# A change to a kernel

A Trainium2 kernel in raw Bass. Each change is traced through the code before it is run; then its result is given, and at the end why.

## The inputs

From the reference program:

~~~python
D_MODEL = 1024
BATCH = 1
SEQ = 512
DEPTH = 1
DEC_BATCH = 1
DEC_SEQ = 512
PAST_LEN = 128
MEM_LEN = 256
MLA_HEADS = 8
QK_NOPE_DIM = 64
QK_ROPE_DIM = 32
V_HEAD_DIM = 64
Q_LORA_RANK = 384
KV_LORA_RANK = 256
MLA_WIDTH = MLA_HEADS * V_HEAD_DIM
FNET_GROUPS = 4
FNET_GROUP_DIM = 128
FNET_WIDTH = FNET_GROUPS * FNET_GROUP_DIM
MIX_WIDTH = MLA_WIDTH + FNET_WIDTH
IN_WIDTH = Q_LORA_RANK + KV_LORA_RANK + QK_ROPE_DIM + FNET_WIDTH
XATTN_HEADS = 4
XATTN_HEAD_DIM = D_MODEL // XATTN_HEADS
D_FF = -(-8 * D_MODEL // (3 * 256)) * 256
ROPE_BASE = 10000.0
Q_BLOCK = 128
NORM_EPS = 1e-6
kernel_name = "hymba_mla_fnet_memory_encoder"
_drawn_inputs = setup_inputs
def setup_inputs(seed: int = 0) -> dict:
    key = jax.random.key(seed)
    ks = jax.random.split(key, 24)
    f32 = jnp.float32
    def w(k, shape, fan_in):
        return jax.random.normal(k, shape, f32) * (fan_in ** -0.5)
    def gain(k, shape):
        return 1.0 + 0.01 * jax.random.normal(k, shape, f32)
    L = DEPTH
    return {
        "x_prompt": jax.random.normal(ks[0], (BATCH, SEQ, D_MODEL), f32),
        "x_sample": jax.random.normal(ks[1], (DEC_BATCH, DEC_SEQ, D_MODEL), f32),
        "mem_prompt": jax.random.normal(ks[2], (BATCH, MEM_LEN, D_MODEL), f32),
        "mem_sample": jax.random.normal(ks[3], (DEC_BATCH, MEM_LEN, D_MODEL), f32),
        "ln_mix_g": gain(ks[4], (L, D_MODEL)),
        "w_in": w(ks[5], (L, D_MODEL, IN_WIDTH), D_MODEL),
        "q_norm_g": gain(ks[6], (L, Q_LORA_RANK)),
        "w_uq": w(ks[7], (L, Q_LORA_RANK, MLA_HEADS * (QK_NOPE_DIM + QK_ROPE_DIM)), Q_LORA_RANK),
        "kv_norm_g": gain(ks[8], (L, KV_LORA_RANK)),
        "w_ukv": w(ks[9], (L, KV_LORA_RANK, MLA_HEADS * (QK_NOPE_DIM + V_HEAD_DIM)), KV_LORA_RANK),
        "w_fnet": w(ks[10], (L, FNET_GROUPS, FNET_GROUP_DIM, FNET_GROUP_DIM), FNET_GROUP_DIM),
        "w_out": w(ks[11], (L, MIX_WIDTH, D_MODEL), MIX_WIDTH),
        "ln_x_g": gain(ks[12], (L, D_MODEL)),
        "mem_norm_g": gain(ks[13], (L, D_MODEL)),
        "w_xq": w(ks[14], (L, D_MODEL, D_MODEL), D_MODEL),
        "w_xkv": w(ks[15], (L, D_MODEL, 2 * D_MODEL), D_MODEL),
        "w_xo": w(ks[16], (L, D_MODEL, D_MODEL), D_MODEL),
        "ln_ffn_g": gain(ks[17], (L, D_MODEL)),
        "w_gate_up": w(ks[18], (L, D_MODEL, 2 * D_FF), D_MODEL),
        "w_down": w(ks[19], (L, D_FF, D_MODEL), D_FF),
        "final_norm_g": gain(ks[20], (D_MODEL,)),
    }
def setup_inputs(seed=0):
    import zlib
    import numpy as np
    out = dict(_drawn_inputs(seed))
    spreads = {}
    factors = {'ln_mix_g': 8.0,
     'q_norm_g': 8.0,
     'kv_norm_g': 8.0,
     'ln_x_g': 8.0,
     'mem_norm_g': 8.0,
     'ln_ffn_g': 8.0,
     'final_norm_g': 5.908}
    for name, (base, spread) in spreads.items():
        noise = np.random.default_rng([zlib.crc32(name.encode()), seed]).standard_normal(out[name].shape)
        drawn = base * np.exp(spread * noise) if base else spread * noise
        out[name] = __import__('jax').numpy.asarray(drawn.astype(out[name].dtype))
    for name, factor in factors.items():
        out[name] = (out[name] * factor).astype(out[name].dtype)
    return out
~~~

## The kernel

This version passes the check below. Parts that the changes do not touch are left out, as marked.

~~~python
from contextlib import ExitStack
import numpy as np
import concourse.bass as bass
from concourse import mybir
F32 = mybir.dt.float32
F32R = mybir.dt.float32r
ALU = mybir.AluOpType
ACT = mybir.ActivationFunctionType
AX = mybir.AxisListType
ds = bass.ds
P = 128
BANK = 512
BANKS = 8
RING = 6
EPS = 1e-6
class Count:
    def __init__(self, sem, per, bias=0):
        self.sem, self.per, self.bias = sem, per, bias
    def at(self, g, n):
        return self.bias + g * self.per + n
# ... lines 21 to 37 left out
def build(nc, x, mem, tables, ln_pair, w_in, q_norm_g, w_uq, kv_norm_g, w_ukv, w_fnet, w_out, ln_x_g,
          mem_norm_g, w_xq, w_xkv, w_xo, w_gate_up, w_down, final_norm_g, y):
    G, S, D = x.shape
    M = mem.shape[1]
# ... lines 42 to 47 left out
    DQ = w_uq.shape[1] // HEADS
# ... lines 49 to 54 left out
    T = S // P
    MT = M // P
    KD = D // P
# ... lines 58 to 62 left out
    FT = FF // P
    CHUNKS = FT // 2
# ... lines 65 to 69 left out
    TEN = {}
# ... lines 71 to 84 left out
    for name, count, product in order:
        TEN[name] = tenancies
        tenancies += count
        if product:
            weight, nk, col, n = product
# ... lines 90 to 93 left out
            tiles += [weight[k * P:(k + 1) * P, col:col + n] for k in rows]
            pass_end[len(tiles) - 1] = tenancies
# ... lines 96 to 104 stand in the diff
    AT = {qp: v for v, qp in enumerate(VISITS)}
    NV = len(VISITS)
    SUM_OF = {"P5": 0, "P6": 1, "P7": 2, "P3": 3}
    DOWN = ("P1", "P2", "P3", "P5", "P6", "P7", "P4")
    NW2 = len(DOWN) * CHUNKS
    SCRATCH = {"P1": 0, "P2": 1, "P4": 2, "P5": 3, "P6": 4, "P7": 5, "P3": 6}
    a_mem = nc.dram_tensor("a_mem", [len(DOWN), CHUNKS, P, S], F32).ap()
    x_mem = nc.dram_tensor("x_mem", [G * T, P, D], F32).ap()
    ctx = ExitStack()
    with ctx:
        nc_base = (nc.sbuf_base + 63) // 64 * 64
        K = 1024
        def at(name, kb, shape, dt=F32):
            return nc.alloc_sbuf_tensor_at(name, shape, dt, offset=nc_base + int(kb * K))
        def sem(name):
            return ctx.enter_context(nc.semaphore(name))
        x_res = at("x_res", 0, [P, G * T, D])
        w_hi = at("w_hi", 32, [P, RING, BANK], F32R)
        w_lo = at("w_lo", 44, [P, RING, BANK], F32R)
        w_raw = at("w_raw", 56, [P, RING, BANK])
        ident = at("ident", 68, [P, P])
# ... lines 126 to 185 left out
        PLACE = {"P1": (70, 78), "P6": (86, 94), "P5": (102, 110), "P7": (118, 126), "P2": (134, 142),
                 "P3": (150, 174), "P4": (158, 166)}
        h_hi = {p: at(f"h_hi_{p}", kb[0], [P, 4, S], F32R) for p, kb in PLACE.items()}
        h_lo = {p: at(f"h_lo_{p}", kb[1], [P, 4, S], F32R) for p, kb in PLACE.items()}
        hf = at("hf", 0, [P, 4, 4, S])
        down_sum = at("down_sum", 0, [P, 4, S])
        act_t = at("act_t", 8, [P, 4, S])
        gate = at("gate", 24, [P, 4, S])
# ... lines 194 to 197 left out
        p1 = at("p1", 198, [P, AHEAD, S])
        gain3 = at("gain3", 154, [P, D])
        junk3 = at("junk3", 178, [P, D])
        h3_tok = at("h3_tok", 118, [P, T, D])
        wd = at("wd", 70, [P, 4 * CHUNKS, BANK])
# ... lines 203 to 205 left out
        y_gain = at("y_gain", 174, [P, D])
        ps = ctx.enter_context(nc.psum_tensor("ps", [P, BANKS, BANK], F32))
# ... lines 208 to 215 left out
        raw_full = [Count(sem(f"raw_full{s}"), NW // RING * 16) for s in range(RING)]
        w_hi_done = Count(sem("w_hi_done"), NW)
        w_ready = Count(sem("w_ready"), NW, RING)
        w_used = Count(sem("w_used"), NW - len(pass_end))
        psum_full = Count(sem("psum_full"), tenancies, 8)
        psum_free = Count(sem("psum_free"), tenancies, 1)
# ... lines 222 to 235 left out
        ffn_gain_in = sem("ffn_gain_in")
# ... lines 237 to 239 left out
        h_ready = Count(sem("h_ready"), 2 * T + MT, T)
# ... lines 241 to 276 left out
        spilled = [sem(f"spilled{b}") for b in range(G)]
        x_back = [sem(f"x_back{b}") for b in range(G)]
        y_gain_in = sem("y_gain_in")
        gu_in = [sem(f"gu_in{r}") for r in range(2)]
# ... lines 281 to 290 stand in the diff
        u2_done = sem("u2_done")
# ... lines 292 to 295 left out
        c11_silu = sem("c11_silu")
        silu_done = sem("silu_done")
        c11_mult = sem("c11_mult")
        mult_done = sem("mult_done")
# ... lines 300 to 307 stand in the diff
        x11_done = sem("x11_done")
# ... lines 309 to 340 left out
                eng.wait_ge(w_used.sem, w_used.at(g, w + 1 - sum(e < w for e in pass_end)))
# ... lines 342 to 350 stand in the diff
            return gu_raw[:, q % 2, k:k + 4, f:f + P]
        def slot_tile(ring, n):
            return ring[:, n % RING, :].rearrange("p (k f) -> p k f", k=4)
        def wait_down_used(eng, w):
            i, c = divmod(w, CHUNKS)
            if c < CHUNKS - 1:
                eng.wait_ge(visit_done, NV + i * (CHUNKS - 1) + c + 1)
# ... lines 358 to 368 left out
        XS_BANK = [(TEN["xo0"] + i) % BANKS for i in range(4)]
        XT_BANK = [(TEN["xo0"] + i) % BANKS for i in (4, 5)]
        XO_BANK = [(TEN["xo0"] + i) % BANKS for i in (6, 7)]
        QK_BANK = (0, 7)
        S_BANK = (5, 6, 1, 2)
        TV_BANK = 3
# ... lines 375 to 381 left out
        def _(sp):
# ... lines 383 to 392 left out
            def load_tile(g, w):
                sp.wait_ge(w_ready.sem, w_ready.at(g, w - RING + 1))
                src = tiles[w]
                sp.dma_start(w_raw[:, w % RING, 0:src.shape[1]], src).then_inc(raw_full[w % RING].sem, 16)
            for g in range(G):
# ... lines 398 to 405 left out
                sp.dma_start(m_gain[:], mem_norm_g.partition_broadcast(P)).then_inc(mem_in, 16)
                sp.dma_start(x_gain[:], ln_x_g.partition_broadcast(P)).then_inc(xgain_in, 16)
                for w in range(W["out0"] + 2 * RING, NW):
                    if w == W["xo0"] + RING:
                        sp.wait_ge(xs_full.sem, xs_full.at(g, 2 * XH))
                        sp.dma_start(gain_n[:], ln_pair[g].partition_broadcast(P)).then_inc(gain_n_in, 16)
                    load_tile(g, w)
            sp.wait_ge(psum_full.sem, psum_full.at(G, -2 * T + 1))
            sp.dma_start(gain3[:], ln_pair[1].partition_broadcast(P)).then_inc(ffn_gain_in, 16)
            def first_tile(v):
# ... lines 416 to 425 stand in the diff
                col = (q % 2) * FF + (q // 2) * 2 * P
                sp.dma_start(gu_raw[:, q % 2], w_gate_up[:, col:col + 2 * P].rearrange("(k p) f -> p k f", p=P)
                             ).then_inc(gu_in[q % 2], 16)
            def spill(b):
                for t in range(T):
                    sp.dma_start(x_mem[b * T + t], x_res[:, b * T + t, :]).then_inc(spilled[b], 16)
            def store(c):
                sp.wait_ge(c11_mult, c + 1)
                sp.dma_start(a_mem[SCRATCH["P1"], c], act_t[:, 0, :]).then_inc(stored, 16)
                sp.wait_ge(mult_done, 3 * (c + 1))
                sp.dma_start(a_mem[SCRATCH["P2"], c], act_t[:, 2, :]).then_inc(stored, 16)
                sp.dma_start(a_mem[SCRATCH["P4"], c], act_t[:, 3, :]).then_inc(stored, 16)
                sp.wait_ge(down_summed, 4 * (c + 1))
                for p in ("P5", "P6", "P7", "P3"):
                    sp.dma_start(a_mem[SCRATCH[p], c], down_sum[:, SUM_OF[p], :]).then_inc(stored, 16)
            for v in range(4):
                first_tile(v)
            load_group(0)
            first_tile(4)
# ... lines 445 to 450 stand in the diff
                load_group(q)
                if q % 2 == 1 and q >= 3:
                    store((q - 3) // 2)
            sp.wait_ge(w_ready.sem, w_ready.at(G, AT[NQ - 1, "P3"] + 1))
            def load_a(w):
                i, c = divmod(w, CHUNKS)
                if w >= 4:
# ... lines 458 to 493 stand in the diff
            sp.wait_ge(out_sent, 16 * G * T)
        @block.gpsimd
        def _(pool):
            pool.sem_inc(w_ready.sem, w_ready.bias)
            pool.sem_inc(y_ready.sem, y_ready.bias)
            def sub(out, whole, hi):
                return nc.gpsimd.tensor_tensor(out, whole, hi.bitcast(F32), ALU.subtract)
# ... lines 501 to 582 left out
                    weights_lo(g, name)
# ... lines 584 to 609 stand in the diff
                pool.wait_ge(w_hi_done.sem, w_hi_done.at(G, n + 1))
                sub(w_lo[:, n % RING, :], a_raw[:, w % 4, :], w_hi[:, n % RING, :]).then_inc(w_ready.sem, 1)
# ... lines 612 to 617 stand in the diff
                    pool.wait_ge(u4_t_done, t + 1)
                    nc.gpsimd.tensor_tensor(x_res[:, T + t, BANK:D], x_res[:, T + t, BANK:D], u4_t[:, t, :],
                                            ALU.add).then_inc(x22_half, 1)
                    nc.gpsimd.tensor_tensor(x_res[:, T + t, 0:BANK], x_res[:, T + t, 0:BANK], u2_t[:, t, :],
                                            ALU.add).then_inc(x21_half, 1)
        @block.scalar
        def _(act):
            def copy(out, in_):
                return nc.scalar.activation(out, in_, ACT.Copy)
# ... lines 627 to 651 left out
            def bank(ten, n=BANK):
# ... lines 653 to 719 left out
            for g in range(G):
# ... lines 721 to 828 left out
                for t in range(T):
                    weights_hi(g, "xo0", t, t + 1)
                    square(g, None, x_res[:, g * -T + (T + t), :], junk1[:, t, :], t, D)
# ... lines 832 to 854 stand in the diff
                copy(slot_tile(w_hi, n), visit_source(n)).then_inc(w_hi_done.sem, 1)
            def gate_11(q):
                c = q // 2
# ... lines 858 to 894 stand in the diff
                i, c = divmod(w, CHUNKS)
                wait_slot_free(act, n)
                act.wait_ge(a_in[w % 4], 16 * (w // 4 + 1))
                copy(w_hi[:, n % RING, :], a_raw[:, w % 4, :]).then_inc(w_hi_done.sem, 1)
# ... lines 899 to 909 stand in the diff
                    p1_copy(q)
                if gated and p == "P7" and q > 0:
                    gate_rest(q, 3, c22_done, 0)
                if gated and p == "P3" and q > 0:
                    gate_rest(q, 1, c12_done, 1)
                if gated and p == "P2":
# ... lines 916 to 932 left out
            for w in range(NW2):
                i, c = divmod(w, CHUNKS)
                if c == CHUNKS - 1 and DOWN[i] in ("P1", "P5"):
                    for t in range(T):
                        act.wait_ge(tile_full, T * i + t + 1)
                        if i == 0:
# ... lines 939 to 946 stand in the diff
                    last_root(t, t)
                if w + 3 < NW2:
# ... lines 949 to 954 left out
        def _(dve):
# ... lines 956 to 959 left out
            def sub(out, whole, hi):
                return nc.vector.tensor_tensor(out, whole, hi.bitcast(F32), ALU.subtract)
            def bank(ten, n=BANK):
# ... lines 963 to 965 left out
            def lo_out(g, n, ten, out, in_, hi):
                dve.wait_ge(hi_done.sem, hi_done.at(g, n + 1))
                sub(out, in_, hi).then_inc(psum_free.sem, 1)
            def invert(g, batch, cols, start=0):
                dve.wait_ge(stds.sem, stds.at(g, batch + 1))
                nc.vector.reciprocal(rstd[:, start:start + cols], std[:, start:start + cols]).then_inc(rstds.sem, 1)
                dve.wait_ge(rstds.sem, rstds.at(g, batch + 1))
            def normed(out, src, col, gain):
                return nc.vector.scalar_tensor_tensor(out=out, in0=src, scalar=rstd[:, col:col + 1], in1=gain,
                                                      op0=ALU.mult, op1=ALU.mult)
# ... lines 976 to 1060 left out
            for g in range(G):
# ... lines 1062 to 1214 left out
                invert(g, 3, T)
                for t in range(T):
# ... lines 1217 to 1233 stand in the diff
                a12, a22 = (gu_raw[:, q % 2, 4:8, j * P:(j + 1) * P] for j in range(2))
# ... lines 1235 to 1237 left out
                nc.vector.tensor_tensor(s2, s1, a11, ALU.subtract).then_inc(w_summed, 1)
# ... lines 1239 to 1271 stand in the diff
                nc.vector.tensor_tensor(u2[:], ps[:, BANK_Y, :], p1[:, q % AHEAD, :], ALU.add).then_inc(u2_done, 1)
            def add_u4(q):
                dve.wait_ge(visit_done, AT[q, "P5"] + 1)
                dve.wait_ge(u2_done, q + 1)
                nc.vector.tensor_tensor(u4[:], ps[:, BANK_Z, :], u2[:], ALU.add).then_inc(u4_done, 1)
            def quarter(q, p, i, u, uses, bank_p, done):
                c = q // 2
# ... lines 1279 to 1290 stand in the diff
                dve.wait_ge(done, q + 1)
                dve.wait_ge(silu_done, 3 * c + n + 1)
                nc.vector.tensor_tensor(act_t[:, i, :], act_t[:, i, :], gate[:, i, :],
                                        ALU.mult).then_inc(mult_done, 1)
            def gated_11(q):
                c = q // 2
                dve.wait_ge(visit_done, AT[q, "P2"] + 1)
                dve.wait_ge(c11_silu, c + 1)
# ... lines 1299 to 1310 stand in the diff
                nc.vector.tensor_tensor(s1, a21, a22, ALU.add).then_inc(down_summed, 1)
                nc.vector.tensor_tensor(s3, a11, a21, ALU.subtract).then_inc(down_summed, 1)
                dve.wait_ge(down_summed, 4 * c + 2)
                nc.vector.tensor_tensor(s2, s1, a11, ALU.subtract).then_inc(down_summed, 1)
                dve.wait_ge(down_summed, 4 * c + 3)
                nc.vector.tensor_tensor(s4, a12, s2, ALU.subtract).then_inc(down_summed, 1)
            def down_weight(w):
# ... lines 1318 to 1332 stand in the diff
            for q in range(NQ):
                add_u2(q)
                add_u4(q)
                if q == 0:
                    quarter(q, "P3", 1, u4, u4_done, BANK_W, c12_done)
                quarter(q, "P7", 3, u4, u4_done, BANK_V, c22_done)
# ... lines 1339 to 1355 left out
            def last_norm(t):
                dve.wait_ge(stds.sem, stds.at(G, 1 + t + 1))
                nc.vector.reciprocal(rstd[:, t:t + 1], std[:, t:t + 1]).then_inc(rstds.sem, 1)
                dve.wait_ge(rstds.sem, rstds.at(G, 1 + t + 1))
                normed(x_res[:, t, :], x_res[:, t, :], t, y_gain[:]).then_inc(out_ready, 1)
            def down_out(i, t):
# ... lines 1362 to 1372 left out
                if i == 5:
                    dve.wait_ge(x22_half, t + 1)
                    o = x_res[:, T + t, BANK:D]
                    nc.vector.tensor_tensor(o, ps[:, t, :], o, ALU.add).then_inc(x22_done, 1)
                if i == 6:
                    dve.wait_ge(x21_half, t + 1)
                    o = x_res[:, T + t, 0:BANK]
                    nc.vector.tensor_tensor(o, ps[:, t, :], o, ALU.add).then_inc(x21_done, 1)
            dve.wait_ge(y_gain_in, 16)
            for w in range(NW2):
                i, c = divmod(w, CHUNKS)
                if i == 1 and c == CHUNKS - 1:
                    dve.wait_ge(x_back[0], 16 * T)
# ... lines 1386 to 1404 stand in the diff
                down_out(6, t)
                if t >= 1:
                    last_norm(T + t - 1)
            last_norm(2 * T - 1)
        @block.tensor
        def _(pe):
# ... lines 1411 to 1417 left out
            def bank(ten, n=BANK):
# ... lines 1419 to 1421 left out
            def by_tokens(g, name, s_hi, s_lo, count, rows=None, before=None, steps=None):
                nk, n = next((p[1], p[3]) for m, _, p in order if m == name)
                for k in steps or range(nk):
# ... lines 1425 to 1429 left out
                    for t in range(count):
# ... lines 1431 to 1434 left out
                        last = three(bank(TEN[name] + t, n), s_hi[:, r, o], s_lo[:, r, o], w_hi[:, s, 0:n],
# ... lines 1436 to 1440 left out
            def by_features(g, name, m_hi, m_lo, n, split=None, before=None):
                for k in range(KD):
# ... lines 1443 to 1449 left out
                    for f in range(4):
# ... lines 1451 to 1453 left out
                        last = three(bank(TEN[name] + f, n), w_hi[:, s, o], w_lo[:, s, o], m_hi[:, k, 0:n],
# ... lines 1455 to 1459 left out
            def transpose_tokens(g, ten0, h_count, src):
                pe.wait_ge(h_ready.sem, h_ready.at(g, h_count))
                for j in range(2):
                    claim(g, ten0 + j)
                    for i in range(4):
                        o = slice((4 * j + i) * P, (4 * j + i + 1) * P)
                        last = nc.tensor.transpose(ps[:, (ten0 + j) % BANKS, i * P:(i + 1) * P], src[:, o], ident[:])
# ... lines 1467 to 1514 left out
            for g in range(G):
# ... lines 1516 to 1614 left out
                def x_scores(h):
                    if h >= 2:
                        pe.wait_ge(xexps.sem, xexps.at(g, T * (h - 1)))
                    for p in range(2):
                        for t in range(2 * p, 2 * p + 2):
                            for d in range(2):
                                k = 2 * h + d
                                o = slice(t * P, (t + 1) * P)
                                last = three(ps[:, XS_BANK[h % 2 * 2 + p], (t % 2) * M:(t % 2 + 1) * M], qx_hi[:, k, o],
                                             qx_lo[:, k, o], kx_hi[:, k, :], kx_lo[:, k, :], d == 0, d == 1)
                        last.then_inc(xs_full.sem, 1)
                def x_prob_t(h):
                    pe.wait_ge(xprob_ready.sem, xprob_ready.at(g, T * h + T))
                    for b in range(MT):
# ... lines 1629 to 1632 left out
                        for t in range(T):
                            last = nc.tensor.transpose(ps[:, XT_BANK[b], t * P:(t + 1) * P],
                                                       xprob[:, h % 2, t, b * P:(b + 1) * P], ident[:])
                        last.then_inc(xt_full.sem, 1)
                def x_out(h):
                    pe.wait_ge(xt_free.sem, xt_free.at(g, MT * h + MT))
                    for d in range(2):
# ... lines 1640 to 1642 left out
                        for b in range(MT):
                            last = three(ps[:, XO_BANK[d], :], vx_hi[:, b, o], vx_lo[:, b, o], xpt_hi[:, h % 2, b, :],
# ... lines 1645 to 1662 left out
                by_tokens(g, "xo0", act_hi, act_lo, T, before={KD - 2: heads_out})
                by_tokens(g, "xo1", act_hi, act_lo, T)
# ... lines 1665 to 1676 stand in the diff
                        pe.wait_ge(c11_mult, (q - 3) // 2 + 1)
# ... lines 1678 to 1684 stand in the diff
                    if p == "P5":
                        pe.wait_ge(u4_done, q)
                    if p == "P7":
                        pe.wait_ge(c21_done, q)
                    if p == "P3":
                        pe.wait_ge(c12_done, q)
                if p == "P4":
                    pe.wait_ge(c22_done, q + 1)
                s = v % RING
                for k in range(4):
# ... lines 1695 to 1721 stand in the diff
                p = DOWN[i]
                w = i * CHUNKS + c
                n = NV + 2 * w
                first = 4 if p in ("P3", "P6") else 0
                if c == 0:
                    if p == "P1":
                        if t == 0:
                            pe.wait_ge(c11_mult, CHUNKS)
# ... lines 1730 to 1747 left out
                last = three(ps[:, first + t, :], w_hi[:, n % RING, o], w_lo[:, n % RING, o],
# ... lines 1749 to 1767 left out
def kernel(**inputs):
# ... lines 1769 to 1774 left out
    G, S, D = arrays["x"].shape
# ... lines 1776 to 1789 left out
~~~

## The check

Each version is built for the chip and then run in the instruction-level simulator with its race detector on. The run must end, and the outputs must be finite and agree with the reference within bounds. A version can fail by a data race, a semaphore race, a deadlock, NaN or inf, wrong values, a read of memory that it has not written, or a refusal by the build. The simulator fills memory that was never written with NaN and refuses most reads of bytes that still belong to an earlier tile.

## Change 1, to the kernel above

~~~diff
--- before.py
+++ after.py
@@ -96,9 +96,11 @@
     NW = len(tiles)
     assert NW % RING == 0
     NQ = 2 * CHUNKS
-    AHEAD = 3
+    AHEAD = 4
+    EARLY = 2 * AHEAD
+    WD_RING = 8
     FULL_ORDER = ("P1", "P6", "P5", "P7", "P3", "P2", "P4")
-    VISITS = ([(q, "P1") for q in range(AHEAD)] + [(q, "P2") for q in range(AHEAD)]
+    VISITS = ([(q, "P1") for q in range(3)] + [(q, "P2") for q in range(3)] + [(3, "P1"), (3, "P2")]
               + [(0, p) for p in ("P5", "P3", "P6", "P7", "P4")]
               + [(q, p) for q in range(1, AHEAD) for p in ("P6", "P5", "P7", "P3", "P4")]
               + [(q, p) for q in range(AHEAD, NQ) for p in FULL_ORDER])
@@ -281,10 +283,10 @@
         hf_ready = sem("hf_ready")
         b1_full = sem("b1_full")
         b1_copied = sem("b1_copied")
-        t_added = sem("t_added")
+        t_diff = sem("t_diff")
+        t4_diff = sem("t4_diff")
         t_hi = sem("t_hi")
-        t_lo_dve = sem("t_lo_dve")
-        t_lo_pool = sem("t_lo_pool")
+        t_lo = {p: sem(f"t_lo_{p}") for p in ("P5", "P3", "P6", "P7", "P4")}
         w_summed = sem("w_summed")
         visit_done = sem("visit_done")
         p1_copied = sem("p1_copied")
@@ -300,8 +302,11 @@
         down_summed = sem("down_summed")
         stored = sem("stored")
         a_in = [sem(f"a_in{r}") for r in range(4)]
-        wd_in = [sem(f"wd_in{c}") for c in range(CHUNKS)]
-        wd_summed = sem("wd_summed")
+        wd_in = [sem(f"wd_in{r}") for r in range(WD_RING)]
+        b12_diff = sem("b12_diff")
+        b22_diff = sem("b22_diff")
+        b11_diff = sem("b11_diff")
+        b21_diff = sem("b21_diff")
         wd_ready = sem("wd_ready")
         tile_full = sem("tile_full")
         p1_out = sem("p1_out")
@@ -342,9 +347,22 @@
         NORM3 = 0
         BANK_X = (0, 1, 2)
         BANK_Y, BANK_Z, BANK_W, BANK_V = 3, 4, 5, 6
-        B1_BANK = (3, 4, 5, 6, 7, 3, 4, 5)
+        B12_BANK = (3, 4, 5, 6)
+        B22_BANK = (4, 3, 5, 6)
+        def bank_x(q):
+            return 7 if q == 3 else BANK_X[q % 3]
+        DIFFS = {"P5": (1, 1), "P6": (5, 2), "P7": (6, 2)}
+        ROUNDS = {"P5": (1, 2), "P3": (2, 2), "P6": (9, 1), "P7": (13, 1), "P4": (17, 1)}
+        def diff_count(p, k):
+            return DIFFS[p][0] + DIFFS[p][1] * k
+        def round_count(p, k):
+            return ROUNDS[p][0] + ROUNDS[p][1] * k
+        def early_raw(v):
+            return v if v < RING else v - 2
         def visit_source(v):
             q, p = VISITS[v]
+            if v < EARLY:
+                return w_raw[:, early_raw(v), :].rearrange("p (k f) -> p k f", k=4)
             if p in SUM_OF:
                 return w_sum[:, SUM_OF[p], :].rearrange("p (k f) -> p k f", k=4)
             k, f = {"P1": (0, 0), "P2": (4, 0), "P4": (4, P)}[p]
@@ -416,10 +434,11 @@
                 q, p = VISITS[v]
                 k = 0 if p == "P1" else 4
                 col = (q % 2) * FF + (q // 2) * 2 * P
-                sp.wait_ge(w_ready.sem, w_ready.at(G, v - RING + 1))
-                sp.dma_start(w_raw[:, v % RING, :].rearrange("p (k f) -> p k f", k=4),
+                s = early_raw(v)
+                sp.wait_ge(w_ready.sem, w_ready.at(G, (v if v < RING else s + RING) - RING + 1))
+                sp.dma_start(w_raw[:, s, :].rearrange("p (k f) -> p k f", k=4),
                              w_gate_up[k * P:(k + 4) * P, col:col + P].rearrange("(k p) f -> p k f", p=P)
-                             ).then_inc(raw_full[v % RING].sem, 16)
+                             ).then_inc(raw_full[s].sem, 16)
             def load_group(q):
                 if q >= 2:
                     sp.wait_ge(w_ready.sem, w_ready.at(G, AT[q - 2, "P4"] + 1))
@@ -445,6 +464,8 @@
             first_tile(5)
             spill(0)
             load_group(1)
+            first_tile(6)
+            first_tile(7)
             sp.wait_ge(psum_free.sem, psum_free.at(G, 0))
             spill(1)
             for q in range(2, NQ):
@@ -458,36 +479,40 @@
                     sp.wait_ge(w_ready.sem, w_ready.at(G, NV + w - 4 + 1))
                 sp.wait_ge(stored, 16 * 7 * (c + 1))
                 sp.dma_start(a_raw[:, w % 4, :], a_mem[SCRATCH[DOWN[i]], c]).then_inc(a_in[w % 4], 16)
-            WD_ORDER = ("P1", "P2", "P3", "P5")
             FREED = ("P1", "P6", "P5", "P7", "P2", "P3")
             def load_wd(j, c):
                 k, n = ((0, 0), (1, 0), (1, 1), (0, 1))[j]
                 i = j * CHUNKS + c
                 sp.wait_ge(visit_done, AT[NQ - 1, FREED[i // 8]] + 1)
-                if j >= 1:
-                    sp.wait_ge(wd_ready, (j - 1) * CHUNKS + c + 1)
+                if i >= WD_RING:
+                    sp.wait_ge(wd_in[i % WD_RING], i // WD_RING * 16)
                 sp.dma_start(wd[:, i, :], w_down[(2 * c + k) * P:(2 * c + k + 1) * P, n * BANK:(n + 1) * BANK]
-                             ).then_inc(wd_in[c], 16)
+                             ).then_inc(wd_in[i % WD_RING], 16)
+            def load_x(b, t):
+                sp.dma_start(x_res[:, b * T + t, :], x_mem[b * T + t]).then_inc(x_back[b], 16)
             for w in range(4):
                 load_a(w)
                 load_wd(0, w)
-            store(CHUNKS - 1)
             for c in range(4, CHUNKS):
                 load_wd(0, c)
-            sp.wait_ge(visit_done, NV)
-            sp.dma_start(y_gain[:], final_norm_g.partition_broadcast(P)).then_inc(y_gain_in, 16)
-            sp.wait_ge(stored, 16 * 7 * CHUNKS)
-            for w in range(4, NW2):
-                i, c = divmod(w - 4, CHUNKS)
+            for w in range(4, 7):
+                load_a(w)
+            store(CHUNKS - 1)
+            for w in range(7, NW2):
+                i, c = divmod(w - 7, CHUNKS)
                 if i < 3:
                     load_wd(i + 1, c)
                 load_a(w)
-                if i == 1 and c < T:
-                    sp.dma_start(x_res[:, c, :], x_mem[c]).then_inc(x_back[0], 16)
-                if i == 1 and c == T:
-                    sp.wait_ge(mult_done, 3 * CHUNKS)
-                if i == 1 and T < c <= 2 * T:
-                    sp.dma_start(x_res[:, c - 1, :], x_mem[c - 1]).then_inc(x_back[1], 16)
+                if w >= CHUNKS + 7:
+                    if w < CHUNKS + 7 + T:
+                        load_x(0, w - CHUNKS - 7)
+                    if w == CHUNKS + 7 + T:
+                        sp.wait_ge(mult_done, 3 * CHUNKS)
+                    if CHUNKS + 7 + T <= w < CHUNKS + 7 + 2 * T:
+                        load_x(1, w - CHUNKS - 7 - T)
+                if w == 4 * CHUNKS:
+                    sp.wait_ge(visit_done, NV)
+                    sp.dma_start(y_gain[:], final_norm_g.partition_broadcast(P)).then_inc(y_gain_in, 16)
             for i in range(G * T):
                 sp.wait_ge(out_ready, i + 1)
                 sp.dma_start(y[i // T, (i % T) * P:(i % T + 1) * P, :], x_res[:, i, :]).then_inc(out_sent, 16)
@@ -584,26 +609,27 @@
             def visit_lo(n):
                 pool.wait_ge(w_hi_done.sem, w_hi_done.at(G, n + 1))
                 sub(slot_tile(w_lo, n), visit_source(n), slot_tile(w_hi, n)).then_inc(w_ready.sem, 1)
-            def tile_lo(p, k, src, n):
-                pool.wait_ge(t_hi, n)
-                sub(h_lo[p][:, k, :], src, h_hi[p][:, k, :]).then_inc(t_lo_pool, 1)
             pool.wait_ge(spilled[0], 16 * T)
             for f in range(KD):
                 p, k = ("P1", "P2")[f // 4], f % 4
                 pool.wait_ge(psum_free.sem, psum_free.at(G, NORM3 + f + 1))
                 nc.gpsimd.tensor_tensor(hf[:, f // 4, k, :], h_hi[p][:, k, :].bitcast(F32),
                                         h_lo[p][:, k, :].bitcast(F32), ALU.add).then_inc(hf_ready, 1)
-            for n in range(RING, RING + 3):
+                if f == 3:
+                    visit_lo(RING)
+            for n in range(RING + 1, RING + 4):
                 visit_lo(n)
+            pool.wait_ge(hf_ready, KD)
             for k in range(4):
-                tile_lo("P3", k, hf[:, 0, k, :], 4 + k + 1)
-            visit_lo(RING + 3)
+                pool.wait_ge(t_diff, diff_count("P6", k))
+                nc.gpsimd.tensor_tensor(hf[:, 1, k, :], hf[:, 1, k, :], hf[:, 0, k, :],
+                                        ALU.subtract).then_inc(t4_diff, 1)
+            visit_lo(RING + 4)
+            visit_lo(RING + 5)
             for k in range(4):
-                tile_lo("P7", k, hf[:, 2, k, :], 12 + k + 1)
-            visit_lo(RING + 4)
-            for k in range(4):
-                tile_lo("P4", k, hf[:, 1, k, :], 16 + k + 1)
-            for n in range(RING + 5, NV):
+                pool.wait_ge(t_hi, round_count("P4", k))
+                sub(h_lo["P4"][:, k, :], hf[:, 1, k, :], h_hi["P4"][:, k, :]).then_inc(t_lo["P4"], 1)
+            for n in range(RING + 6, NV):
                 visit_lo(n)
             def down_lo(w):
                 n = NV + 2 * w
@@ -612,6 +638,10 @@
             for w in range(NW2):
                 down_lo(w)
                 i, c = divmod(w - 3, CHUNKS)
+                if i == 4:
+                    b21, b22 = wd[:, CHUNKS + c, :], wd[:, 2 * CHUNKS + c, :]
+                    pool.wait_ge(b22_diff, c + 1)
+                    nc.gpsimd.tensor_tensor(b21, b21, b22, ALU.subtract).then_inc(b21_diff, 1)
                 if i == 5 and 2 <= c < 2 + T:
                     t = c - 2
                     pool.wait_ge(x_back[1], 16 * T)
@@ -832,23 +862,30 @@
                 root(g, 4 * T + MT, 0, T)
                 weights_hi(g, "xo0", T, KD)
                 weights_hi(g, "xo1")
-            for f in range(KD):
+            def first_hi(f):
                 p, k = ("P1", "P2")[f // 4], f % 4
                 act.wait_ge(psum_full.sem, psum_full.at(G, NORM3 + f + 1))
                 copy(h_hi[p][:, k, :], ps[:, NORM3 + f, :]).then_inc(hi_done.sem, 1)
+            for f in range(4):
+                first_hi(f)
             act.wait_ge(psum_free.sem, psum_free.at(G, 0))
             for t in range(T):
                 square(G, t, x_res[:, T + t, :], junk3[:], T + t, D)
             root(G, T, T, T)
+            for f in range(4, KD):
+                first_hi(f)
             def p1_copy(q):
                 act.wait_ge(visit_done, AT[q, "P1"] + 1)
                 if q >= AHEAD:
                     act.wait_ge(u2_done, q - AHEAD + 1)
-                copy(p1[:, q % AHEAD, :], ps[:, BANK_X[q % 3], :]).then_inc(p1_copied, 1)
+                copy(p1[:, q % AHEAD, :], ps[:, bank_x(q), :]).then_inc(p1_copied, 1)
             def visit_hi(n):
                 wait_slot_free(act, n)
                 q, p = VISITS[n]
-                if p in SUM_OF:
+                if n < EARLY:
+                    s = early_raw(n)
+                    act.wait_ge(raw_full[s].sem, raw_full[s].at(G, 32))
+                elif p in SUM_OF:
                     act.wait_ge(w_summed, 4 * q + SUM_OF[p] + 1)
                 else:
                     act.wait_ge(gu_in[q % 2], 16 * (q // 2 + 1))
@@ -858,37 +895,40 @@
                 act.wait_ge(visit_done, AT[q, "P2"] + 1)
                 if c >= 1:
                     act.wait_ge(c11_mult, c)
-                nc.scalar.activation(gate[:, 0, :], ps[:, BANK_X[q % 3], :], ACT.Silu).then_inc(c11_silu, 1)
+                nc.scalar.activation(gate[:, 0, :], ps[:, bank_x(q), :], ACT.Silu).then_inc(c11_silu, 1)
             def gate_rest(q, i, done, n):
                 act.wait_ge(done, q + 1)
                 nc.scalar.activation(gate[:, i, :], gate[:, i, :], ACT.Silu).then_inc(silu_done, 1)
-            for q in range(AHEAD):
+            for q in range(3):
                 p1_copy(q)
                 visit_hi(RING + q)
+            def t_round(p, k, src):
+                copy(h_hi[p][:, k, :], src).then_inc(t_hi, 1)
             act.wait_ge(spilled[1], 16 * T)
-            for f in range(4):
-                act.wait_ge(b1_full, f + 1)
-                copy(hf[:, 2, f, :], ps[:, B1_BANK[f], :]).then_inc(b1_copied, 1)
             for k in range(4):
-                act.wait_ge(t_added, k + 1)
-                copy(h_hi["P5"][:, k, :], hf[:, 3, k, :]).then_inc(t_hi, 1)
+                act.wait_ge(b1_full, k + 1)
+                copy(hf[:, 2, k, :], ps[:, B12_BANK[k], :]).then_inc(b1_copied, 1)
+            for k in range(4):
+                act.wait_ge(t_diff, diff_count("P5", k))
+                t_round("P5", k, hf[:, 3, k, :])
                 act.wait_ge(b1_full, 4 + k + 1)
-                copy(hf[:, 0, k, :], ps[:, B1_BANK[4 + k], :]).then_inc(b1_copied, 1)
-            for k in range(4):
-                act.wait_ge(b1_copied, 4 + k + 1)
-                copy(h_hi["P3"][:, k, :], hf[:, 0, k, :]).then_inc(t_hi, 1)
+                t_round("P3", k, ps[:, B22_BANK[k], :])
             visit_hi(RING + 3)
             for k in range(4):
-                act.wait_ge(t_added, 4 + k + 1)
-                copy(h_hi["P6"][:, k, :], hf[:, 3, k, :]).then_inc(t_hi, 1)
-            for k in range(4):
-                act.wait_ge(t_added, 8 + k + 1)
-                copy(h_hi["P7"][:, k, :], hf[:, 2, k, :]).then_inc(t_hi, 1)
+                act.wait_ge(t_diff, diff_count("P6", k))
+                t_round("P6", k, hf[:, 0, k, :])
+            p1_copy(3)
             visit_hi(RING + 4)
             for k in range(4):
-                act.wait_ge(t_added, 12 + k + 1)
-                copy(h_hi["P4"][:, k, :], hf[:, 1, k, :]).then_inc(t_hi, 1)
+                act.wait_ge(t_diff, diff_count("P7", k))
+                t_round("P7", k, hf[:, 2, k, :])
             visit_hi(RING + 5)
+            for k in range(4):
+                act.wait_ge(t4_diff, k + 1)
+                t_round("P4", k, hf[:, 1, k, :])
+            visit_hi(RING + 6)
+            visit_hi(RING + 7)
+            act.wait_ge(t_lo["P5"], 4)
             gate_11(0)
             def down_hi(w):
                 n = NV + 2 * w
@@ -899,11 +939,11 @@
                 if n + 1 - RING < NV:
                     wait_slot_free(act, n + 1)
                 if i < 3:
-                    act.wait_ge(wd_in[c], 16 * (i + 1))
+                    act.wait_ge(wd_in[w % WD_RING], 16 * (w // WD_RING + 1))
                 else:
-                    act.wait_ge(wd_summed, (i - 3) * CHUNKS + c + 1)
+                    act.wait_ge((b12_diff, b22_diff, b11_diff, b21_diff)[i - 3], c + 1)
                 copy(w_hi[:, (n + 1) % RING, :], wd_tile(i, c)).then_inc(w_hi_done.sem, 1)
-            for v in range(RING, NV):
+            for v in range(EARLY, NV):
                 q, p = VISITS[v]
                 gated = q % 2 == 0
                 if p == "P1":
@@ -939,8 +979,8 @@
                             copy(u2_t[:, t, :], ps[:, t, :]).then_inc(p1_out, 1)
                         else:
                             copy(u4_t[:, t, :], ps[:, t, :]).then_inc(p5_out, 1)
-                if i == 5 and 4 <= c < 4 + T:
-                    t = c - 4
+                if i == 5 and 6 <= c < 6 + T:
+                    t = c - 6
                     if t == 0:
                         act.wait_ge(rstds.sem, rstds.at(G, 1))
                     act.wait_ge(x12_done, t + 1)
@@ -1217,17 +1257,10 @@
                     normed(h_tok[:, t, :], x_res[:, g * -T + (T + t), :], t, gain_n[:]).then_inc(h_ready.sem, 1)
                 add_to_x(g, "xo0", 0)
                 add_to_x(g, "xo1", 1)
-            for f in range(KD):
-                p, k = ("P1", "P2")[f // 4], f % 4
-                lo_out(G, f, NORM3 + f, h_lo[p][:, k, :], ps[:, NORM3 + f, :], h_hi[p][:, k, :])
-            dve.wait_ge(ffn_gain_in, 16)
-            invert(G, 0, T, T)
-            for t in range(T):
-                normed(h3_tok[:, t, :], x_res[:, T + t, :], T + t, gain3[:]).then_inc(h_ready.sem, 1)
             def weight_sums(q):
                 dve.wait_ge(gu_in[q % 2], 16 * (q // 2 + 1))
                 if q == 0:
-                    dve.wait_ge(w_ready.sem, w_ready.at(G, RING))
+                    dve.wait_ge(w_ready.sem, w_ready.at(G, 4))
                 else:
                     dve.wait_ge(w_ready.sem, w_ready.at(G, max(AT[q - 1, p] for p in SUM_OF) + 1))
                 a11, a21 = (gu_raw[:, q % 2, 0:4, j * P:(j + 1) * P] for j in range(2))
@@ -1239,33 +1272,49 @@
                 nc.vector.tensor_tensor(s3, a11, a21, ALU.subtract).then_inc(w_summed, 1)
                 dve.wait_ge(w_summed, 4 * q + 2)
                 nc.vector.tensor_tensor(s4, a12, s2, ALU.subtract).then_inc(w_summed, 1)
+            def first_lo(f):
+                p, k = ("P1", "P2")[f // 4], f % 4
+                lo_out(G, f, NORM3 + f, h_lo[p][:, k, :], ps[:, NORM3 + f, :], h_hi[p][:, k, :])
+            for f in range(4):
+                first_lo(f)
             weight_sums(0)
-            def t_low(p, k, src, n):
-                dve.wait_ge(t_hi, n)
-                sub(h_lo[p][:, k, :], src, h_hi[p][:, k, :]).then_inc(t_lo_dve, 1)
+            dve.wait_ge(ffn_gain_in, 16)
+            invert(G, 0, T, T)
+            for t in range(T):
+                normed(h3_tok[:, t, :], x_res[:, T + t, :], T + t, gain3[:]).then_inc(h_ready.sem, 1)
+                if t == 0:
+                    for f in range(4, KD):
+                        first_lo(f)
+            def t_minus(out, whole, part):
+                nc.vector.tensor_tensor(out, whole, part, ALU.subtract).then_inc(t_diff, 1)
+            def t_low(p, k, src):
+                dve.wait_ge(t_hi, round_count(p, k))
+                sub(h_lo[p][:, k, :], src, h_hi[p][:, k, :]).then_inc(t_lo[p], 1)
+            dve.wait_ge(spilled[1], 16 * T)
             for k in range(4):
+                dve.wait_ge(b1_full, k + 1)
+                dve.wait_ge(hf_ready, k + 1)
+                t_minus(hf[:, 3, k, :], ps[:, B12_BANK[k], :], hf[:, 0, k, :])
+            def from_b22(k):
+                b22 = ps[:, B22_BANK[k], :]
+                dve.wait_ge(b1_full, 4 + k + 1)
+                dve.wait_ge(t_diff, diff_count("P5", k))
+                t_minus(hf[:, 0, k, :], b22, hf[:, 3, k, :])
                 dve.wait_ge(b1_copied, k + 1)
-                dve.wait_ge(hf_ready, k + 1)
-                nc.vector.tensor_tensor(hf[:, 3, k, :], hf[:, 2, k, :], hf[:, 0, k, :],
-                                        ALU.subtract).then_inc(t_added, 1)
-                if k >= 1:
-                    t_low("P5", k - 1, hf[:, 3, k - 1, :], k)
-            t_low("P5", 3, hf[:, 3, 3, :], 4)
+                t_minus(hf[:, 2, k, :], b22, hf[:, 2, k, :])
+                t_low("P3", k, b22)
+            from_b22(0)
+            t_low("P5", 0, hf[:, 3, 0, :])
+            t_low("P5", 1, hf[:, 3, 1, :])
+            t_low("P5", 2, hf[:, 3, 2, :])
+            from_b22(1)
+            t_low("P5", 3, hf[:, 3, 3, :])
+            from_b22(2)
+            from_b22(3)
             for k in range(4):
-                dve.wait_ge(b1_copied, 4 + k + 1)
-                dve.wait_ge(t_lo_dve, k + 1)
-                nc.vector.tensor_tensor(hf[:, 3, k, :], hf[:, 0, k, :], hf[:, 3, k, :],
-                                        ALU.subtract).then_inc(t_added, 1)
-                if k >= 1:
-                    t_low("P6", k - 1, hf[:, 3, k - 1, :], 8 + k)
-            t_low("P6", 3, hf[:, 3, 3, :], 12)
+                t_low("P6", k, hf[:, 0, k, :])
             for k in range(4):
-                nc.vector.tensor_tensor(hf[:, 2, k, :], hf[:, 0, k, :], hf[:, 2, k, :],
-                                        ALU.subtract).then_inc(t_added, 1)
-            dve.wait_ge(hf_ready, KD)
-            for k in range(4):
-                nc.vector.tensor_tensor(hf[:, 1, k, :], hf[:, 1, k, :], hf[:, 3, k, :],
-                                        ALU.subtract).then_inc(t_added, 1)
+                t_low("P7", k, hf[:, 2, k, :])
             def add_u2(q):
                 dve.wait_ge(visit_done, AT[q, "P6"] + 1)
                 dve.wait_ge(p1_copied, q + 1)
@@ -1279,12 +1328,12 @@
                 dve.wait_ge(visit_done, AT[q, p] + 1)
                 dve.wait_ge(uses, q + 1)
                 out = gate if q % 2 == 0 else act_t
-                if q % 2 == 0 and c == 0 and i == 3:
-                    dve.wait_ge(t_lo_dve, 8)
+                if q % 2 == 0 and c == 0:
+                    dve.wait_ge(t_lo["P5"], 4)
                 if q % 2 == 1 and c >= 1:
                     dve.wait_ge(stored, 16 * 7 * c)
                 if q % 2 == 1 and c == 0:
-                    dve.wait_ge(t_lo_pool, 12)
+                    dve.wait_ge(t_lo["P4"], 4)
                 nc.vector.tensor_tensor(out[:, i, :], ps[:, bank_p, :], u[:], ALU.add).then_inc(done, 1)
             def gated(q, i, done, n):
                 c = q // 2
@@ -1299,12 +1348,12 @@
                 if c >= 1:
                     dve.wait_ge(stored, 16 * 7 * c)
                 else:
-                    dve.wait_ge(t_lo_pool, 12)
-                nc.vector.tensor_tensor(act_t[:, 0, :], ps[:, BANK_X[q % 3], :], gate[:, 0, :],
+                    dve.wait_ge(t_lo["P4"], 4)
+                nc.vector.tensor_tensor(act_t[:, 0, :], ps[:, bank_x(q), :], gate[:, 0, :],
                                         ALU.mult).then_inc(c11_mult, 1)
             def down_sums(c):
                 if c == 0:
-                    dve.wait_ge(t_lo_pool, 12)
+                    dve.wait_ge(t_lo["P6"], 4)
                 dve.wait_ge(mult_done, 3 * c + 3)
                 s1, s2, s3, s4 = (down_sum[:, i, :] for i in range(4))
                 a11, a21, a12, a22 = (act_t[:, i, :] for i in range(4))
@@ -1318,15 +1367,16 @@
                 n = NV + 2 * w + 1
                 i, c = divmod(w, CHUNKS)
                 b11, b21, b22, b12 = (wd[:, j * CHUNKS + c, :] for j in range(4))
+                if i == 2:
+                    b = 3 * CHUNKS + c
+                    dve.wait_ge(wd_in[b % WD_RING], 16 * (b // WD_RING + 1))
+                    nc.vector.tensor_tensor(b12, b12, b11, ALU.subtract).then_inc(b12_diff, 1)
                 if i == 3:
-                    dve.wait_ge(wd_in[c], 16 * 4)
-                    nc.vector.tensor_tensor(b12, b12, b11, ALU.subtract).then_inc(wd_summed, 1)
+                    dve.wait_ge(b12_diff, c + 1)
+                    nc.vector.tensor_tensor(b22, b22, b12, ALU.subtract).then_inc(b22_diff, 1)
                 if i == 4:
-                    nc.vector.tensor_tensor(b22, b22, b12, ALU.subtract).then_inc(wd_summed, 1)
-                if i == 5:
-                    nc.vector.tensor_tensor(b11, b22, b11, ALU.subtract).then_inc(wd_summed, 1)
-                if i == 6:
-                    nc.vector.tensor_tensor(b21, b21, b22, ALU.subtract).then_inc(wd_summed, 1)
+                    dve.wait_ge(b22_diff, c + 1)
+                    nc.vector.tensor_tensor(b11, b22, b11, ALU.subtract).then_inc(b11_diff, 1)
                 dve.wait_ge(w_hi_done.sem, w_hi_done.at(G, n + 1))
                 sub(w_lo[:, n % RING, :], wd_tile(i, c), w_hi[:, n % RING, :]).then_inc(wd_ready, 1)
             weight_sums(1)
@@ -1386,19 +1436,19 @@
                 if c == CHUNKS - 1 and i in (1, 2, 4, 5):
                     for t in range(T):
                         down_out(i, t)
-                if i == 5 and c < 2:
-                    for t in (2 * c, 2 * c + 1):
+                if i == 5 and c < T:
+                    for t in (c,):
                         dve.wait_ge(p5_out, t + 1)
                         dve.wait_ge(u2_t_done, t + 1)
                         nc.vector.tensor_tensor(u4_t[:, t, :], u4_t[:, t, :], u2_t[:, t, :],
                                                 ALU.add).then_inc(u4_t_done, 1)
-                if i == 5 and 2 <= c < 4:
-                    for t in (2 * c - 4, 2 * c - 3):
+                if i == 5 and 1 <= c < 1 + T:
+                    for t in (c - 1,):
                         dve.wait_ge(u4_t_done, t + 1)
                         o = x_res[:, t, BANK:D]
                         nc.vector.tensor_tensor(o, u4_t[:, t, :], o, ALU.add).then_inc(x12_done, 1)
-                if i == 5 and 6 <= c < 6 + T:
-                    last_norm(c - 6)
+                if i == 6 and c < T:
+                    last_norm(c)
                 if w + 3 < NW2:
                     down_weight(w + 3)
             for t in range(T):
@@ -1665,12 +1715,12 @@
             transpose_features(G, NORM3, 0, h_tok)
             def product(v):
                 q, p = VISITS[v]
-                out = ps[:, {"P1": BANK_X[q % 3], "P2": BANK_X[q % 3], "P6": BANK_Y, "P5": BANK_Z, "P3": BANK_W,
+                out = ps[:, {"P1": bank_x(q), "P2": bank_x(q), "P6": BANK_Y, "P5": BANK_Z, "P3": BANK_W,
                              "P7": BANK_V, "P4": BANK_V}[p], :]
                 pe.wait_ge(w_ready.sem, w_ready.at(G, v + 1))
                 if p == "P1":
-                    if q < 3:
-                        pe.wait_ge(psum_free.sem, psum_free.at(G, NORM3 + q + 1))
+                    if q < AHEAD:
+                        pe.wait_ge(psum_free.sem, psum_free.at(G, NORM3 + bank_x(q) + 1))
                     elif q % 2 == 1:
                         pe.wait_ge(c11_silu, (q - 3) // 2 + 1)
                     else:
@@ -1678,7 +1728,7 @@
                 if p == "P2":
                     pe.wait_ge(p1_copied, q + 1)
                 if q == 0 and p in ("P5", "P3", "P6", "P7"):
-                    pe.wait_ge(b1_copied, KD)
+                    pe.wait_ge(t_lo["P3"], {"P5": 1, "P6": 2, "P3": 3, "P7": 4}[p])
                 if q > 0:
                     if p == "P6":
                         pe.wait_ge(u2_done, q)
@@ -1695,27 +1745,30 @@
                     if q == 0:
                         if p in ("P1", "P2"):
                             pe.wait_ge(psum_free.sem, psum_free.at(G, NORM3 + (k if p == "P1" else 4 + k) + 1))
-                        if p in ("P5", "P6"):
-                            pe.wait_ge(t_lo_dve, (0 if p == "P5" else 4) + k + 1)
-                        if p in ("P3", "P7", "P4"):
-                            pe.wait_ge(t_lo_pool, ("P3", "P7", "P4").index(p) * 4 + k + 1)
+                        if p not in ("P1", "P2"):
+                            pe.wait_ge(t_lo[p], k + 1)
                     o = slice(k * P, (k + 1) * P)
                     last = three(out, w_hi[:, s, o], w_lo[:, s, o], h_hi[p][:, k, :], h_lo[p][:, k, :],
                                  k == 0 and p not in ("P2", "P4"), k == 3, p in ("P2", "P4"))
                 last.then_inc(visit_done, 1)
-            for v in range(4):
+            def second_group(f, bank):
+                for t in range(T):
+                    last = nc.tensor.transpose(ps[:, bank, t * P:(t + 1) * P],
+                                               h3_tok[:, t, f * P:(f + 1) * P], ident[:])
+                last.then_inc(b1_full, 1)
+            for v in range(5):
                 product(v)
             pe.wait_ge(h_ready.sem, h_ready.at(G, T))
-            for f in range(KD):
-                if f < 5:
-                    pe.wait_ge(psum_free.sem, psum_free.at(G, NORM3 + B1_BANK[f] + 1))
-                else:
-                    pe.wait_ge(b1_copied, f - 4)
-                for t in range(T):
-                    last = nc.tensor.transpose(ps[:, B1_BANK[f], t * P:(t + 1) * P],
-                                               h3_tok[:, t, f * P:(f + 1) * P], ident[:])
-                last.then_inc(b1_full, 1)
-            for v in range(4, NV):
+            for k in range(4):
+                pe.wait_ge(psum_free.sem, psum_free.at(G, NORM3 + B12_BANK[k] + 1))
+                second_group(k, B12_BANK[k])
+            product(5)
+            for k in range(4):
+                was = B12_BANK.index(B22_BANK[k])
+                pe.wait_ge(b1_copied, was + 1)
+                pe.wait_ge(t_diff, diff_count("P5", was))
+                second_group(4 + k, B22_BANK[k])
+            for v in range(6, NV):
                 product(v)
             TAIL = 3
             def down_tile(i, c, t):
~~~

### Trace

1. The diff in order.
   - Constants: `AHEAD` 4, `EARLY` 8, `WD_RING` 8, and `VISITS` gains `(3, "P1"), (3, "P2")`.
   - Semaphores: `t_diff`, `t4_diff`, `t_lo[p]`, an eight-slot `wd_in` and four `*_diff` replace the older counts.
   - Helpers: `bank_x`, `diff_count`, `round_count` and `early_raw`.
   - SP: two more first tiles into `w_raw`; `load_wd` by ring; `store(CHUNKS - 1)` after `load_a(4..6)`; `load_x`; the `y_gain` load moved to `w == 4 * CHUNKS`.
   - Pool: the P4 difference, lo parts, and `b21`.
   - ACT: `first_hi` split, rounds from PSUM, new down waits.
   - DVE: `first_lo` split, differences from PSUM, `down_weight` differences, tail schedule.
   - PE: `product` banks, `second_group`.

2. Sizes: D_FF = 11 * 256 = 2816, so CHUNKS = 11, NQ = 22, NV = 154, NW2 = 77. `VISITS` has 3 + 3 + 2 + 5 + 15 + 126 = 154 entries, so the new order still covers every visit. Visits 6 and 7 are (3, P1) and (3, P2); visit 8 is (0, P5).

3. Is a `w_raw` slot reused too soon? `early_raw(6)` = 4 and `early_raw(7)` = 5. `first_tile(6)` waits `w_ready.at(G, 4 + RING - RING + 1)` = 5 visits, so the lo part of visit 4, the last reader of slot 4, is done. ACT waits `raw_full[s].at(G, 32)`, the second load into that slot, while the first left it at 16. `visit_source(v)` sends v < 8 to `w_raw`. Closed.

4. Does `p1` fit with four slots? It starts at 198 KiB and takes 4 * 2048 = 8192 bytes, ending at 206 * 1024 = 210944 bytes past `nc_base`. The Trainium skill gives about 208 KiB usable, 212992 bytes. That leaves about 1,900 bytes; nothing printed puts it over.

5. Early PSUM. (3, P1) writes bank 7 after `psum_free` at NORM3 + 8, which is the first group's feature 7. `B12_BANK` and `B22_BANK` stay in 3 to 6. For B22, k = 0 goes to bank 4: `was` = 1, and PE waits `b1_copied` 2 and `t_diff` 1 + 1 = 2, so both readers of the B12 data in that bank have ended. The product into bank 3 (P6) waits `t_lo["P3"]` 2; bank 3 held B22 k = 1, whose last DVE read is `t_low("P3", 1, ...)`, and that DVE step waited for ACT's rounding of the same bank. P5 in bank 4 waits 1, P3 in bank 5 waits 3, P7 in bank 6 waits 4. All match `B22_BANK`.

6. Counts of `t_diff`: P5 gives 1 to 4; then each k of `from_b22` gives P6 and P7, so P6 k = 0 is 5, P7 k = 0 is 6, and P6 k = 3 is 11. `diff_count` agrees. `t_hi`: P5 and P3 alternate, 1, 2 up to 8; P6 9 to 12, P7 13 to 16, P4 17 to 20. `round_count` agrees. Pool's P4 difference reads `hf[:, 0, k]` after 5 + 2k, which is the value P6 wrote. No count is off.

7. Does the early part stall? DVE's `first_lo(4..7)` come after `normed` for t = 0 and need `first_hi(4..7)`, which ACT issues after `root`. `invert` needs only `root`. Pool's `visit_lo(6)` needs ACT's `visit_hi(6)`, after `p1_copy(0)`, which needs visit 0; the gate on PE's P1 products is `psum_free` and `w_ready`. The chain is acyclic.

8. `load_wd`: slots i = 0..43 are loaded in ascending order. Load i waits for `wd_in[i % 8]` at `i // 8 * 16`, so one DMA per semaphore is in flight; for i = 43, slot 3 waits 80. ACT for w = 32 waits `wd_in[0]` 16 * 5 = 80, which is load 32. DVE for `b12` with b = 33 waits `wd_in[1]` 80. No mixed increments.

9. `store` and `load_a(4..6)`: `store(c)` begins after `c11_mult` c + 1, and DVE's `gated_11` waited `stored` at 112 * c first. Hence the stores of two chunks never overlap on `stored`, and `load_a(6)` waiting 112 * 7 needs only stores already issued. `load_x(0, 0)` comes at w = 18, after `load_a(10)` waited 112 * 11, so the `down_sum` and `act_t` bytes under `x_res` have been read. The removed explicit wait on `stored` is covered.

10. `down_weight`: at i = 2 DVE makes `b12`, at i = 3 `b22`, at i = 4 `b11`; Pool makes `b21` after `b22_diff` c + 1. The raw `b22` is used at i = 2, and DVE itself passed `w_hi_done` for that tile before i = 3 overwrites it. These order correctly, provided that DVE reaches them.

11. The moved `y_gain` load. SP now has `if w == 4 * CHUNKS:` then `sp.dma_start(y_gain[:], ...).then_inc(y_gain_in, 16)`, that is, at w = 44, after `load_a(44)`. The earlier load, placed before the long loop, is deleted. Who waits for it? DVE has `dve.wait_ge(y_gain_in, 16)` directly in front of `for w in range(NW2):`. That line lies between the hunks starting at old lines 1318 and 1386, and the offset between them stays +50, so it is unchanged. DVE must therefore have `y_gain_in` at 16 before its first trip.

12. Can SP reach w = 44 without that DVE loop? `load_a(44)` waits `w_ready.at(G, NV + 44 - 4 + 1)` = NV + 41, which is Pool's `down_lo(40)`. That waits for `w_hi_done` of the first copy in `down_hi(40)`. ACT issues in order, so `down_hi(33)` must pass first, and its i = 3 wait is `b12_diff` at least 1. Only DVE's `down_weight(22)` gives that increment, and the loop calls it as `down_weight(w + 3)` at w = 19. The loop's first call is `down_weight(3)`, so at most tiles 0 to 2 belong in front of it, in lines left out. DVE waits for SP, SP for Pool, Pool for ACT, ACT for DVE.

13. Could another line raise `y_gain_in`? The only printed increment is the SP one at w = 44; all else printed is a wait. The old position needed only `visit_done` NV and loads, so it closed; the new one does not.

14. Forecast: the cycle holds on every schedule and needs no timing luck. Steps 3 to 10 give no certain fault before it. The run is expected to stop with DVE on `y_gain_in`, after the gate and up products, while the down products are starting.

Verdict before the run: it deadlocks (chance of passing: 3 in 100).

### Result

The version failed with a data race.

~~~text
PsumBankConflict: PSUM bank conflict (core 0): DVE READ(ps) and the earlier Activation READ(ps) both use PSUM bank 3, partitions 0-31, and nothing orders them: the earlier instruction is Activation instruction #723 and engine DVE is only synchronized with Activation instructions through #719.
Prior Instruction I-4221 : ACT Activation wait:S[b1_full]>=1 out=[dt.float32@hf_127_set+4096:[[8192, 128], [1, 512]]] in=[dt.float32@ps_set+1536:[[4096, 128], [1, 512]], 0, 1, 0] func=ActivationFunctionType.Copy  update:S[b1_copied]++1
Current Instruction I-6668 : DVE TensorTensor wait:S[hf_ready]>=1 out=[dt.float32@hf_127_set+6144:[[8192, 128], [1, 512]]] in=[dt.float32@ps_set+1536:[[4096, 128], [1, 512]], dt.float32@hf_127_set:[[8192, 128], [1, 512]]] op=AluOpType.subtract  update:S[t_diff]++1
~~~

## Trying a fix

ACT's copy of B12 k = 0 (`b1_full` 1, `ps` offset 1536 = bank 3, into `hf` offset 4096) and DVE's subtraction (`hf_ready` 1, into 6144) read one bank unordered. The change made DVE read `ps[:, B12_BANK[k], :]` after `b1_full` alone; it formerly read the copy after `b1_copied`. The trace, step 5, ordered PE's overwrite but not the two readers. DVE must wait for ACT's read. `from_b22` has the same slip: both subtractions may meet ACT's P3 rounding, since only `t_low` waits for it; `t_hi` at 2 + 2k must come first. DVE's side suits both, as ACT's P5 rounds need DVE's differences. Steps 11 to 13 also hold: `y_gain_in` belongs in `last_norm`, the printed reader of `y_gain`.

~~~diff
--- before.py
+++ after.py
@@ -1293,10 +1293,10 @@
             dve.wait_ge(spilled[1], 16 * T)
             for k in range(4):
-                dve.wait_ge(b1_full, k + 1)
+                dve.wait_ge(b1_copied, k + 1)
                 dve.wait_ge(hf_ready, k + 1)
                 t_minus(hf[:, 3, k, :], ps[:, B12_BANK[k], :], hf[:, 0, k, :])
             def from_b22(k):
                 b22 = ps[:, B22_BANK[k], :]
-                dve.wait_ge(b1_full, 4 + k + 1)
+                dve.wait_ge(t_hi, round_count("P3", k))
                 dve.wait_ge(t_diff, diff_count("P5", k))
                 t_minus(hf[:, 0, k, :], b22, hf[:, 3, k, :])
@@ -1405,4 +1405,5 @@
             down_weight(2)
             def last_norm(t):
+                dve.wait_ge(y_gain_in, 16)
                 dve.wait_ge(stds.sem, stds.at(G, 1 + t + 1))
                 nc.vector.reciprocal(rstd[:, t:t + 1], std[:, t:t + 1]).then_inc(rstds.sem, 1)
@@ -1429,5 +1430,4 @@
                     o = x_res[:, T + t, 0:BANK]
                     nc.vector.tensor_tensor(o, ps[:, t, :], o, ALU.add).then_inc(x21_done, 1)
-            dve.wait_ge(y_gain_in, 16)
             for w in range(NW2):
                 i, c = divmod(w, CHUNKS)
~~~

ACT's copies and P3 rounds now precede every DVE read of their bank. Each follows a full wait, so `b1_full` is implied. ACT needs only the P5 differences there, which DVE issues first, so no cycle arises. `last_norm` first runs at w = 66, while SP loads `y_gain` at w = 44, so that cycle opens too. No count or space changes. The main risk is a fault in the down or tail schedule, partly left out, that the early stop hid. Chance of passing: 77 in 100.

The patched version passed the check.

The run confirms that the four edits together pass the check; the patched version was not run on a chip. The two waits cure the conflicts by ordering ACT's read of a bank before DVE's. They rule out the overlap of those reads and give them the order that was missing, fixing which of the two comes first. DVE still subtracts from PSUM, as the change intended. No run tested the `from_b22` edit or the `y_gain_in` move alone. `dve.wait_ge(b1_copied, k + 1)` in `from_b22` is now redundant.

## Why change 1 failed

The rule that decides the case is the bank × quadrant rule: two engines may not use one PSUM bank and quadrant at once, reads against reads included. The Trainium skill's PSUM page measured ScalarE-read with VectorE-read raising `PSUM_COLLISION` and returning wrong data, so on a chip the error and wrong data are to be expected when the two reads overlap.

Before the change DVE took both B12 and B22 from ACT's copies in SBUF, so in these steps it read no bank at all.

The trace in hindsight. Step 5 went wrong. It wrote that "both readers of the B12 data in that bank have ended", so it knew of two readers, but tested them only against the next PE write and never against each other. For B22 it named the wait inside `t_low`, which orders that read after ACT's rounding, but the two `t_minus` reads of the same bank come before that wait. Hence step 14's "no certain fault before it" is also false, and so is its forecast that the run stops with DVE on `y_gain_in`. Step 13 is wrong that the old position of the `y_gain` load needed only `visit_done` NV and loads: SP also had `store(CHUNKS - 1)` in front of it, with its waits on `c11_mult`, `mult_done` and `down_summed`.

The cycle of steps 11 to 13 holds in the printed code, but no run reached it: the conflict comes where ACT and DVE read the first of the second group's transposes, long before the down products. The patched version does not have it, since its wait in `last_norm` is first met at w = 66, past the load at w = 44.

To carry over. When a change makes a second engine read a PSUM bank directly instead of an SBUF copy, check the two readers against each other as well as against the bank's next writer. A shared wait on the producer does not order them.
